# A change to a kernel

A Trainium2 kernel in raw Bass. Each change is traced through the code before it is run; then its result is given, and at the end why.

## The inputs

From the reference program:

~~~python
D_MODEL = 1024
BATCH = 1
SEQ = 512
DEPTH = 2
CHUNK = 64
Q_BLOCK = 128
A_HEADS = 8
A_HEAD_DIM = 64
A_WIDTH = A_HEADS * A_HEAD_DIM
IDX_HEADS = 8
IDX_DIM = 64
TOPK_MAX = 256
B_HEADS = 8
B_Q_LORA = 384
B_KV_LORA = 256
B_NOPE = 64
B_ROPE = 32
B_QK = B_NOPE + B_ROPE
B_V = 64
B_WIDTH = B_HEADS * B_V
ROPE_BASE = 10000.0
REL_BUCKETS = 32
REL_MAX_DIST = 128
D_FF = 2816
CONV_W = 3
EPS = 1e-6
IN_SIZES = (A_WIDTH, A_WIDTH, A_WIDTH,
            IDX_HEADS * IDX_DIM, IDX_DIM, IDX_HEADS,
            B_Q_LORA, B_KV_LORA, B_ROPE,
            D_MODEL, D_MODEL)
IN_COLS = 3 * A_WIDTH + IDX_HEADS * IDX_DIM + IDX_DIM + IDX_HEADS + B_Q_LORA + B_KV_LORA + B_ROPE + 2 * D_MODEL
DEPTH_2 = 1
HEAD_DIM = 64
DIL_PATTERNS = ((128, 1), (512, 4), (2048, 16))
DIL_BLOCK = 128
B_KV_HEADS = 2
B_GROUP = B_HEADS // B_KV_HEADS
CMP_LEN = 32
CMP_STRIDE = 16
CMP_HIDDEN = 128
SEL_BLOCK = 64
SEL_TOPN = 16
SEL_Q_CHUNK = 64
CMP_OVERLAP = (1.0, 2.0, 2.0, 2.0, 1.0)
WIN_LEN = 512
def setup_inputs(seed=0):
    out = dict(first_inputs(seed))
    for name, value in second_inputs(seed + 1).items():
        if name != "x":
            out[name + "_2"] = value
    return out
def setup_inputs(seed=0):
    import zlib
    import numpy as np
    out = dict(_drawn_inputs(seed))
    spreads = {}
    factors = {'rel_bias': 4.186,
     'norm_mix': 2.941,
     'a_q_norm': 8.0,
     'a_k_norm': 8.0,
     'b_cq_norm': 8.0,
     'b_ckv_norm': 8.0,
     'b_q_norm': 8.0,
     'b_k_norm': 8.0,
     'b_gate': 8.0,
     'conv_b': 4.359,
     'norm1_g_2': 8.0,
     'rel_bias_2': 5.532,
     'cmp_k_b1_2': 23.528,
     'cmp_v_b1_2': 64.0,
     'norm2_g_2': 4.819,
     'norm_f_g_2': 7.439}
    for name, (base, spread) in spreads.items():
        noise = np.random.default_rng([zlib.crc32(name.encode()), seed]).standard_normal(out[name].shape)
        drawn = base * np.exp(spread * noise) if base else spread * noise
        out[name] = jnp.asarray(drawn.astype(out[name].dtype))
    for name, factor in factors.items():
        out[name] = (out[name] * factor).astype(out[name].dtype)
    return out
~~~

## The kernel

This version passes the check below. Parts that the changes do not touch are left out, as marked.

~~~python
from contextlib import ExitStack
import numpy as np
import concourse.bass as bass
from concourse import mybir
F32 = mybir.dt.float32
F32R = mybir.dt.float32r
ALU = mybir.AluOpType
ACT = mybir.ActivationFunctionType
P = 128
S = 512
D = 1024
DC = D // P
LAYERS = 2
HEADS = 8
HD = 64
# ... lines 16 to 18 left out
QK, ROPE = 96, 32
FF = 2816
FC = FF // P
QB = S // P
# ... lines 23 to 29 left out
WT = 8
RING = 4
SPLIT = 2
HALVES = ((0, 12), (12, 10))
ARENA = 62
WIN = 2 * P * 2 + P
# ... lines 36 to 56 left out
C_ONE = 128
# ... lines 58 to 61 left out
C_EPS = C_VALID + 1
C_PERM = C_EPS + 1
C_COS = C_PERM + P
# ... lines 65 to 74 stand in the diff
INDEX = [(b, h) for b in range(1, QB) for h in range(HEADS)]
BESIDE_INDEX = [("cq", 0), ("cq", 1), ("cq", 2), ("ckv", 0), ("ckv", 1), ("qa", 0), ("qa", 1), ("qa", 2), ("qa", 3)]
INDEX_COUNT = (4, 4, 2, 2, 2, 2, 2, 3, 3)
# ... lines 78 to 83 left out
ROW_NORMS = ("lat", "b", "qk")
ROW_STAT = dict(lat=1, qk=0, b=1)
SPREADS_B = [(k, c) for c in range(4) for k in ("qn", "kn", "qr", "kr") if c < 2 or k[1] == "n"]
# ... lines 87 to 103 stand in the diff
        t += gates + projections if j else projections + gates
    t += [(("out", j), "v") for j in range(DC)]
    for part, (first, n) in enumerate(HALVES):
        t += [(("up", j), "v") for j in range(2 * first, 2 * (first + n))]
        t += [(("down", part, j), "v") for j in range(DC)]
# ... lines 109 to 118 stand in the diff
    t += [(("out", j), "v") for j in range(DC)]
    for part, (first, n) in enumerate(HALVES):
        for j in range(first, first + n):
# ... lines 122 to 136 left out
MIX, FFN = 0, 1
# ... lines 138 to 152 left out
class Section:
    def __init__(self, sem, name, passes, tiles, items):
        self.items = items
# ... lines 156 to 158 left out
        for n, (key, eng) in enumerate(tiles):
# ... lines 160 to 166 left out
        self.groups = len([0 for n in range(self.pairs) if closes(items[2 * n])])
        self.tile_done = sem(name + "tile_done")
        self.taken = {"v": sem(name + "tile_taken_v"), "a": sem(name + "tile_taken_a")}
# ... lines 170 to 177 left out
    def tile_no(self, key):
        return self.index[key]
    def wait_done(self, eng, L, key):
        eng.wait_ge(self.tile_done, L * self.tiles + self.index[key] + 1)
    def wait_taken(self, eng, L, key):
        who, c = self.release[self.index[key]]
        eng.wait_ge(self.taken[who], L * self.count[who] + c)
def cols(ap, first, n=1):
    return ap[:, first:first + n]
def two_blocks_kernel(nc, x_t, stream, par1, par2, consts, rows32, rows8, tables, spread, out_t, rows, scratch):
    with ExitStack() as ctx:
        def sb(name, shape, dt=F32):
            return ctx.enter_context(nc.sbuf_tensor(name, shape, dt))
        def sem(name):
            return ctx.enter_context(nc.semaphore(name))
        ring = sb("weight_ring", [P, RING, WT * P])
        w_hi = sb("w_hi", [P, SPLIT, WT * P], F32R)
        w_lo = sb("w_lo", [P, SPLIT, WT * P], F32R)
        x = sb("x", [P, DC, S])
        cst = sb("cst", [P, C_N])
# ... lines 198 to 205 left out
        work = sb("work", [P, 6, S])
# ... lines 207 to 212 left out
        psum = [ctx.enter_context(nc.psum_tensor(f"out_tile{i}", [P, S], F32)) for i in range(4)]
        turn = [ctx.enter_context(nc.psum_tensor(f"turned{i}", [P, S], F32)) for i in range(2)]
        stat = [ctx.enter_context(nc.psum_tensor(f"stat{i}", [P, S], F32)) for i in range(2)]
        def chunks(first, n):
            return arena[:, first:first + n, :]
        def parts(hi, lo, step=1):
            def at(k, cols=slice(0, S), rows=slice(0, P)):
# ... lines 220 to 222 left out
        qa, ka, va, vb = chunks(0, 4), chunks(4, 4), chunks(8, 4), chunks(12, 4)
        h_mix = parts(24, 54)
        qn, qr, kn, kr = chunks(16, 4), chunks(20, 2), chunks(32, 4), chunks(22, 2)
        turned1 = chunks(54, 2 * SLOTS)
        strips = chunks(24, 8)
        qi, ki = chunks(32, 4), chunks(36, 1)
        misc, kr_all = chunks(37, 1), chunks(38, 1)
        rows_hi = arena_r[:, 39, :]
        cq, ckv = parts(40, 43), parts(46, 48)
# ... lines 232 to 241 left out
        aq, ak, av, bq = chunks(0, 4), chunks(4, 4), chunks(8, 4), chunks(12, 4)
        kc, vc = parts(32, 34), parts(36, 38)
# ... lines 244 to 246 left out
        ksl, kw, v2 = chunks(47, 2), chunks(49, 2), chunks(51, 2)
# ... lines 248 to 256 left out
        ones = cols(cst, C_ONE, P)
# ... lines 258 to 260 left out
        wi = small[:, 0:32].rearrange("p (b h) -> p b h", h=HEADS)
        negmax, rsum, rinv = small[:, 32:40], small[:, 40:48], small[:, 48:56]
        top8 = small[:, 56:64]
        A = Section(sem, "one_", LAYERS, plan_first(), ITEMS_1)
        B = Section(sem, "two_", 1, plan_second(), ITEMS_2)
        norms = Norms(sem)
        landed = [sem(f"weights_landed{i}") for i in range(RING)]
# ... lines 268 to 280 left out
        strips_ready = sem("strips_ready")
        maskb_ready = sem("maskb_ready")
# ... lines 283 to 288 stand in the diff
        row_square = sem("row_square")
        row_used = sem("row_used")
# ... lines 291 to 303 left out
        weights_hi = sem("weights_hi")
        weights_split = sem("weights_split")
# ... lines 306 to 325 left out
        def plain(eng):
            eng.sem_inc(waited, 1)
        @block.sync
        def _(sp):
            total = LAYERS * W1_TILES + W2_TILES
            for i in range(XPARTS):
                part = slice(i * DC // XPARTS, (i + 1) * DC // XPARTS)
                sp.dma_start(x[:, part, :], x_t[:, part, :]).then_inc(load_x[i], 16)
                if i == 1:
                    sp.dma_start(cst[:, 0:C_COS], consts[:, 0:C_COS]).then_inc(load_first, 16)
# ... lines 336 to 350 left out
        def _(pe):
            state = {"block": 0, "begin": False}
            def matmul(out, lhs, rhs, start, stop, **kw):
                for n, (l, r) in enumerate(((lhs[1], rhs[0]), (lhs[0], rhs[1]), (lhs[0], rhs[0]))):
                    ins = pe.matmul(out, l, r, start=start and n == 0, stop=stop and n == 2, **kw)
                    if state["begin"]:
                        ins.then_inc(weights_begun, 1)
                        state["begin"] = False
                return ins
            def stage(sec, L, tiles, base):
                def weight(i=None, per=0, wide=1):
                    b = state["block"]
                    state["block"] += wide
                    n, at = b // WT, slice(b % WT * P, (b % WT + wide) * P)
# ... lines 365 to 377 left out
                def linear(key, rhs, nk, m=P, ready=None, signal=h_ready):
                    ps = bank(key)
                    for k in range(nk):
                        w = weight()
                        if ready is not None:
                            pe.wait_ge(signal, ready + (k + 1))
                        ins = matmul(ps[0:m, :], (w[0][:, 0:m], w[1][:, 0:m]), rhs(k), start=(k == 0), stop=(k == nk - 1))
                    ins.then_inc(sec.tile_done, 1)
                def linear_pair(keys, rhs, nk, ready=None, signal=h_ready, beside={}, used=False):
                    banks = [bank(key) for key in keys]
                    for k in range(nk):
                        if k in beside:
                            beside[k]()
                        for ps in banks:
                            w = weight()
                            if ready is not None and ps is banks[0]:
                                pe.wait_ge(signal, ready + (k + 1))
                            ins = matmul(ps[:, :], w, rhs(k), start=(k == 0), stop=(k == nk - 1))
                            if k == nk - 1:
                                ins.then_inc(sec.tile_done, 1)
                        if used and k < nk - 1:
                            ins.then_inc(h_used, 1)
                def token_major(name, lhs, nk, width=S, beside=None):
                    for k in range(nk):
                        if beside is not None and k in beside:
                            beside[k]()
                        w = weight(wide=4)
                        for b in range(QB):
                            ps = bank((name, b)) if k == 0 else psum[sec.tile_no((name, b)) % 4]
                            ins = matmul(ps[:, 0:width], lhs(k, slice(b * P, (b + 1) * P)), [part[:, 0:width] for part in w], start=(k == 0),
                                         stop=(k == nk - 1))
                            if k == nk - 1:
                                ins.then_inc(sec.tile_done, 1)
# ... lines 411 to 440 left out
                def spread_rows(key, norm):
# ... lines 442 to 449 left out
                    for rows, start in ((rows_hi, True), (rows_lo, False)):
                        g = slice(64 * c, 64 * c + 64) if kind in ("qr", "kr") else slice(32 * c, 32 * c + 4)
                        at = dict(ka=P, kn=P, qr=2 * P, kr=3 * P).get(kind, 0)
# ... lines 453 to 456 left out
                def attention(score, values, turned, keys, beside={}):
                    items, group = sec.items, 0
                    for i in range(sec.pairs + LAG_PV):
# ... lines 460 to 465 left out
                        if LAG_TURN <= i < sec.pairs + LAG_TURN:
                            for n in (2 * (i - LAG_TURN), 2 * (i - LAG_TURN) + 1):
# ... lines 468 to 470 left out
                                for k in range(keys(items[n])[0]):
                                    width = keys(items[n])[1]
# ... lines 473 to 475 left out
                        if i >= LAG_PV:
                            m = i - LAG_PV
                            pair = items[2 * m:2 * m + 2]
                            _, _, b = pair[0]
                            pe.wait_ge(sec.turn_taken, L * sec.turns + 2 * m + 2)
                            if opens(pair[0]) and group >= 2:
                                pe.wait_ge(sec.pv_taken, L * sec.groups + group - 1)
                            nk, width = keys(pair[0])
# ... lines 484 to 503 left out
            with pe.Fori(0, LAYERS) as L:
                state["block"] = 0
                weight, bank, lines, token_major, norm_sum, attention, linear_tiles, sums = stage(A, L, W1_TILES, 0)
                linear, linear_pair = lines
                latent_sums, head_sums, rope_sums, spread_rows = sums
                linear_pair((("qi", 0), ("qi", 1)), h_mix, DC, ready=L * 5 * DC, beside={2: lambda: norm_sum(L, MIX)},
# ... lines 510 to 517 stand in the diff
                for b in range(QB):
# ... lines 519 to 525 stand in the diff
                        latent_sums("cq", QLC, 0)
                    for q in index_batch(n):
                        b, h = INDEX[q]
                        r = slice(h % 2 * HD, h % 2 * HD + HD)
                        pe.matmul(bank(("idx", b, h))[:, 0:(b + 1) * P], qi[r, h // 2, b * P:(b + 1) * P],
                                  ki[r, 0, 0:(b + 1) * P], start=True, stop=True).then_inc(A.tile_done, 1)
# ... lines 532 to 535 left out
                    if key == ("qa", 3):
                        spread_rows("ckv", "lat")
                for key, lhs in ((("krr",), ident), (("krp",), perm)):
# ... lines 539 to 545 stand in the diff
                for r in range(2):
                    linear(("uqr", r), cq, QLC)
                head_sums("qa", 2, 0, True, False)
# ... lines 549 to 583 left out
                def pads_over():
                    A.wait_done(pe, L, ("vb", QB - 1))
                    for _ in range(W1_BLOCKS["pad"] // WT):
# ... lines 587 to 593 stand in the diff
                    plain(pe)
                def values_over():
                    A.wait_taken(pe, L, ("vb", QB - 1))
                    plain(pe)
                def score1(banks, pair):
                    kind, h, b = pair[0]
                    keys, queries = slice(0, (b + 1) * P), slice(b * P, (b + 1) * P)
                    if kind == "b":
# ... lines 602 to 605 left out
                        for e in range(2):
                            at = (h + e) % 4 * ROPE
# ... lines 608 to 619 left out
                    if (h, b) == (0, 1):
                        pe.wait_ge(selected, L * (QB - 1) + QB - 1)
# ... lines 622 to 639 left out
                for part, (first, n) in enumerate(HALVES):
                    n0 = A.tile_no(("up", 2 * first))
                    v0, at = A.release[n0][1], state["block"]
# ... lines 643 to 647 left out
                    with pe.Fori(1 - part, n // 2) as i:
                        for s in (0, 2):
                            pe.wait_ge(A.taken["v"], L * A.count["v"] + i * 4 + (v0 + s - 3))
# ... lines 651 to 660 left out
                pe.wait_ge(A.taken["a"], L * A.count["a"] + A.count["a"])
                pe.wait_ge(A.taken["v"], L * A.count["v"] + A.count["v"] - 2)
                pe.wait_ge(A.turn_taken, L * A.turns + A.turns)
            state["block"] = 0
            weight, bank, lines, token_major, norm_sum, attention, linear_tiles, _ = stage(B, 0, 0, LAYERS * W1_TILES)
# ... lines 666 to 679 stand in the diff
                    matmul(ps[:, 0:64].rearrange("p (g n) -> p g n", n=32), w, both(src, at), start=(k == 0), stop=False,
                           skip_group_check=True)
# ... lines 682 to 687 stand in the diff
            matmul(ps[:, 0:64], w2k, gelu(0, slice(0, 64)), start=True, stop=True).then_inc(B.tile_done, 1)
            ps = bank(("vcmp",))
            pe.wait_ge(gelu_done, 2)
            for g in range(2):
                ins = matmul(ps[:, g * HD:(g + 1) * HD], gelu(1, slice(g * 32, g * 32 + P)), [w[:, 0:HD] for w in w2v],
# ... lines 693 to 702 stand in the diff
            token_major("av", h_mix, DC)
            for c in range(4):
                linear(("bq", c), h_mix, DC)
            B.wait_taken(pe, 0, ("bq", 3))
            B.wait_taken(pe, 0, ("vcmp",))
# ... lines 708 to 735 left out
            for part, (first, n) in enumerate(HALVES):
                n0 = B.tile_no(("gate", first))
                v0, a0, at = B.release[n0 + 1][1] - 1, B.release[n0][1] - 1, state["block"]
                pe.wait_ge(B.taken["v"], v0)
# ... lines 740 to 744 left out
                with pe.Fori(1 - part, n // 2) as i:
                    for s in (0, 2):
                        pe.wait_ge(B.taken["a"], i * 2 + (a0 + s // 2 - 1))
                        pe.wait_ge(B.taken["v"], i * 2 + (v0 + s // 2 - 1))
# ... lines 749 to 759 left out
        def _(act):
# ... lines 761 to 769 left out
            def load_strips(dst, t, signal):
                act.wait_ge(rows_out, 16 * (t + 1))
                row = P * (WIN - 1)
                src = bass.AP(tensor=scratch.tensor, offset=t * HEADS * row + P - 1,
# ... lines 774 to 807 left out
            def norm_upper(base, dst, used=None, last=None):
                for k in range(DC):
# ... lines 810 to 815 left out
                    act.activation(dst(k)[0], turn[k % 2][:, :], ACT.Copy).then_inc(normed_hi, 1)
            def p1col(L, c):
                return p1[:, bass.ds(L * PC_N + c, 1)]
            def take(sec, L, key, dst, rows=P):
                act.activation(dst, psum[sec.tile_no(key) % 4][0:rows, :], ACT.Copy).then_inc(sec.taken["a"], 1)
            def attention(sec, L, turned, width):
                items = sec.items
                for n in range(len(items) + 2 * LAG_TURN):
                    if n < len(items):
                        sec.wait_taken(act, L, ("score",) + items[n])
# ... lines 826 to 829 left out
                    if n >= 2 * LAG_TURN:
# ... lines 831 to 834 left out
                        act.wait_ge(sec.turn_done, L * len(items) + m + 1)
# ... lines 836 to 850 left out
            with act.Fori(0, LAYERS) as L:
                def take_tile(key, dst, rows=P):
                    A.wait_done(act, L, key)
                    take(A, L, key, dst, rows)
                def square_and_take(key, dst):
                    A.wait_done(act, L, key)
                    row_square_of(L, key, psum[A.tile_no(key) % 4][:, :])
                    take(A, L, key, dst)
                root(L, MIX)
# ... lines 860 to 867 stand in the diff
                        count = L * (QLC + KVLC) + m * QLC + k + 1
                        act.wait_ge(latent_raw, count)
                        act.activation(dst(k)[0], latent_bank(name, k), ACT.Copy).then_inc(latent_hi, 1)
# ... lines 871 to 884 left out
                for r in range(2):
                    A.wait_done(act, L, ("uqr", r))
                    act.activation(qr[:, r, :], psum[A.tile_no(("uqr", r)) % 4][:, :], ACT.Copy).then_inc(rope_raw, 1)
# ... lines 888 to 901 left out
                for b in range(QB):
                    take_tile(("va", b), va[:, b, :])
# ... lines 904 to 913 stand in the diff
                norm_upper(L * 3 * DC + DC, h_ffn)
                for j in range(DC):
                    for g, name in ((1, "gb"), (0, "ga")):
# ... lines 917 to 920 left out
                        act.activation(work[:, 2 * (j % 2) + g, :], psum[A.tile_no((name, j)) % 4][:, :], ACT.Sigmoid,
                                       bias=p1[:, bass.ds(c, 1)]).then_inc(A.taken["a"], 1)
# ... lines 923 to 930 left out
                for part, (first, n) in enumerate(HALVES):
                    n0 = A.tile_no(("up", 2 * first))
                    v0 = A.release[n0][1]
                    with act.Fori(0, n // 2) as i:
                        for s in range(4):
# ... lines 936 to 940 left out
                            if s >= 2:
                                g = 2 * (s - 2) + 1
                                act.wait_ge(A.taken["v"], L * A.count["v"] + i * 4 + (v0 + g))
                                act.activation(work[:, s + 2, :], work[:, g, :], ACT.Silu).then_inc(silu_done, 1)
# ... lines 945 to 950 left out
            norm_upper(LAYERS * 3 * DC, h_mix, LAYERS * 2 * (DC - 1), lambda: B.wait_done(act, 0, ("aq", 1)))
# ... lines 952 to 957 left out
            B.wait_done(act, 0, ("kcmp",))
            act.activation(k_cmp[:, 0, 0:64], psum[B.tile_no(("kcmp",)) % 4][:, 0:64], ACT.Copy)\
               .then_inc(B.taken["a"], 1)
            B.wait_done(act, 0, ("vcmp",))
            act.activation(v_cmp[0:NCMP, 0, 0:P], psum[B.tile_no(("vcmp",)) % 4][0:NCMP, 0:P], ACT.Copy)\
# ... lines 963 to 992 left out
        def _(dve):
            def took(ins, sec):
                ins.then_inc(sec.taken["v"], 1)
            def tile(sec, L, key):
                sec.wait_done(dve, L, key)
                return psum[sec.tile_no(key) % 4]
# ... lines 999 to 1057 left out
                    took(dve.tensor_tensor(qi[:, c, :], tile(A, L, ("qi", c))[:, :], scale, ALU.mult), A)
# ... lines 1059 to 1078 left out
            def attention(sec, L, bias, width, gate, target, beside):
                items, group = sec.items, 0
                for i in range(sec.pairs + LAG_PV):
# ... lines 1082 to 1091 left out
                    if 1 <= i <= sec.pairs:
# ... lines 1093 to 1098 left out
                        if kind == "cmp" and b == 0:
                            dve.drain()
                            ins = dve.tensor_tensor(rinv[:, c:c + 2], rinv[:, c:c + 2],
# ... lines 1102 to 1109 left out
                    if i >= LAG_PV and closes(items[2 * (i - LAG_PV)]):
                        m = i - LAG_PV
                        kind, h, _ = items[2 * m]
                        dve.wait_ge(sec.pv_done, L * sec.pairs + m + 1)
                        split(stat[group % 2][:, :], target(kind, h // 2)).then_inc(sec.pv_taken, 1)
# ... lines 1115 to 1138 left out
            for twice in range(2):
                dve.tensor_tensor(pos[:, 1, :, twice], p2[:, P2_POS:P2_POS + 16], pos[:, 0, :, twice].bitcast(F32),
                                  ALU.subtract)
            with dve.Fori(0, LAYERS) as L:
# ... lines 1143 to 1148 stand in the diff
                def add_index(n):
                    for q in index_batch(n):
                        b, h = INDEX[q]
# ... lines 1152 to 1180 left out
                def latent_input(name, n, column, dst):
                    m, factor = ("cq", "ckv").index(name), spread_wait(L, name)
                    for k in range(n + 1):
                        if k < n:
# ... lines 1185 to 1187 left out
                            ins = dve.scalar_tensor_tensor(out=latent_bank(name, k), in0=chunk, scalar=p1col(L, column + k),
# ... lines 1189 to 1193 left out
                        if k >= 1:
                            hi, lo = dst(k - 1)
                            dve.wait_ge(latent_hi, L * (QLC + KVLC) + m * QLC + k)
                            ins = dve.tensor_tensor(lo, latent_bank(name, k - 1), hi.bitcast(F32), ALU.subtract)
# ... lines 1198 to 1227 left out
                def apply_two(keys, count):
                    for name, c in keys:
                        dst = buffers[name][:, c, :]
# ... lines 1231 to 1252 left out
                for j in range(DC):
# ... lines 1254 to 1262 left out
                    split(work[:, 4, :], merged(j)).then_inc(merged_done, 1)
# ... lines 1264 to 1297 left out
                    ps = tile(B, 0, ("aq", c))[:, :]
                    took(dve.scalar_tensor_tensor(out=aq[:, c, :], in0=ps, scalar=-HD ** -0.5, in1=scale, op0=ALU.mult,
                                                  op1=ALU.mult), B)
            scale = inverse_root(LAYERS, MIX)
            norm_input(LAYERS * 3 * DC, lambda k: cols(p1, LAYERS * PC_N + k), scale, h_mix, scale_queries)
# ... lines 1303 to 1323 stand in the diff
                cb = work[:, e, 200:201]
                dve.tensor_tensor(cb, ps[:, 64:65], cols(p2, b1), ALU.add)
# ... lines 1326 to 1334 left out
                dve.tensor_scalar(th, th, 1.0, 0.5, ALU.add, ALU.mult)
                dve.drain()
# ... lines 1337 to 1345 stand in the diff
                took(dve.tensor_copy(gates[:, b, :], ps[:, 256:280]), B)
            for c in range(2, 4):
                took(dve.tensor_scalar(aq[:, c, :], tile(B, 0, ("aq", c))[:, :], -HD ** -0.5, None, ALU.mult), B)
            for c in range(4):
                took(dve.tensor_copy(ak[:, c, :], tile(B, 0, ("ak", c))[:, :]), B)
            for b in range(QB):
                took(dve.tensor_copy(av[:, b, :], tile(B, 0, ("av", b))[:, :]), B)
            for c in range(4):
                took(dve.tensor_scalar(bq[:, c, :], tile(B, 0, ("bq", c))[:, :], -HD ** -0.5, None, ALU.mult), B)
# ... lines 1355 to 1359 left out
            def gate2(item):
# ... lines 1361 to 1363 left out
                at = 3 * h + ("cmp", "sel", "win").index(kind)
# ... lines 1365 to 1377 left out
            for part, (first, n) in enumerate(HALVES):
                n0 = B.tile_no(("gate", first))
                a0 = B.release[n0][1] - 1
                with dve.Fori(0, n // 2) as i:
                    for s in (1, 3):
                        dve.wait_ge(B.tile_done, i * 4 + (n0 + s + 1))
                        dve.wait_ge(B.taken["a"], i * 2 + (a0 + s // 2 + 1))
# ... lines 1385 to 1390 left out
            last = inverse_root(LAYERS + 1, MIX)
            for k in range(DC):
                dve.scalar_tensor_tensor(out=arena[:, k, :], in0=x[:, k, :], scalar=cols(p2, P2_NF + k),
                                         in1=last, op0=ALU.mult, op1=ALU.mult)\
# ... lines 1395 to 1414 stand in the diff
            def normalise(sec, L, n, gate):
                kind, h, b = sec.items[n]
                pool.wait_ge(sec.inverse_ready, L * sec.pairs + n // 2 + 1)
                plain(pool)
# ... lines 1419 to 1425 stand in the diff
            pool.wait_ge(load_first, 16)
            with pool.Fori(0, LAYERS) as L:
# ... lines 1428 to 1434 left out
                pool.wait_ge(maskb_ready, L * 2 + 1)
                plain(pool)
# ... lines 1437 to 1442 stand in the diff
                    pool.sem_inc(weights_split, 1)
                for n in range(0, A.turns, 2):
# ... lines 1445 to 1448 left out
                    if n == A.turns // 4 + 2:
                        pool.wait_ge(strips_in, L * 16 + 16)
                        plain(pool)
                        pool.memset(strips[0:64, :, S - 64:S], BIG).then_inc(strips_ready, 1)
                    normalise(A, L, n, None)
# ... lines 1454 to 1465 stand in the diff
                    normalise(B, 0, n, None)
                    continue
# ... lines 1468 to 1470 left out
                at = 3 * h + ("cmp", "sel", "win").index(kind)
# ... lines 1472 to 1493 left out
    for half in range(2):
# ... lines 1495 to 1532 left out
def _blocks(w, order="col", width=P):
    k = w.shape[0] // P
    n = -(-w.shape[1] // width)
    out = np.zeros((n, k, P, P), w.dtype)
    for j in range(n):
        part = w[:, j * width:(j + 1) * width]
        out[j, :, :, :part.shape[1]] = part.reshape(k, P, part.shape[1])
    if order == "row":
        out = out.transpose(1, 0, 2, 3)
    return out.reshape(n * k, P, P)
def _paired(blocks, k):
    first = blocks[:2 * k].reshape(2, k, P, P).transpose(1, 0, 2, 3).reshape(-1, P, P)
    return np.concatenate([first, blocks[2 * k:]])
# ... lines 1546 to 1554 left out
    for at, n in HALVES:
# ... lines 1556 to 1559 left out
def _twice(w):
    return np.concatenate([w, w], axis=1)
def _columns(v):
    return v.reshape(-1, P).T
def _stream(a):
    parts = []
    for l in range(LAYERS):
        z = a["w_in"][l]
# ... lines 1568 to 1575 stand in the diff
        parts += [_blocks(ukv[:, :, 0].reshape(KVL, -1)), np.zeros((W1_BLOCKS["fill"], P, P), z.dtype)]
        parts += [_blocks(ka), _blocks(va, "row"), _blocks(ukv[:, :, 1].reshape(KVL, -1), "row")]
        parts += [np.zeros((W1_BLOCKS["pad"], P, P), z.dtype)]
        parts += [_merge(_blocks(a["w_proj_a"][l]), _blocks(a["w_proj_b"][l]), _blocks(ga), _blocks(gb))]
        up = a["w_up"][l]
        parts += [_paired(_blocks(a["w_out"][l]), DC)] + _ffn(up[:, :FF], up[:, FF:], a["w_down"][l])
# ... lines 1582 to 1593 stand in the diff
    b = np.concatenate(parts)
    assert b.shape[0] == WT * (LAYERS * W1_TILES + W2_TILES)
    return np.ascontiguousarray(b.reshape(-1, WT, P, P).transpose(0, 2, 1, 3)).reshape(-1, P, WT * P)
def _parameters(a):
    p = np.zeros((P, LAYERS, PC_N), np.float32)
    for l in range(LAYERS):
# ... lines 1600 to 1605 left out
        for gain, plain, turned in ((a["b_q_norm"][l], PC_BQ, PC_BQR), (a["b_k_norm"][l], PC_BK, PC_BKR)):
            q[:, plain], q[:, turned] = np.tile(gain[:HD], 2), np.tile(gain[HD:], 4)
# ... lines 1608 to 1617 left out
def kernel(**inputs):
# ... lines 1619 to 1638 left out
    scratch = nc.dram_tensor("bias_rows", (3, HEADS, P * (WIN - 1)), F32, kind="Internal").ap()
    rows = nc.dram_tensor("bias_kept", (3 * HEADS, WIN), F32, kind="Internal").ap()
# ... lines 1641 to 1644 left out
~~~

## The check

Each version is built for the chip and then run in the instruction-level simulator with its race detector on. The run must end, and the outputs must be finite and agree with the reference within bounds. A version can fail by a data race, a semaphore race, a deadlock, NaN or inf, wrong values, a read of memory that it has not written, or a refusal by the build. The simulator fills memory that was never written with NaN and refuses most reads of bytes that still belong to an earlier tile.

## Change 1, to the kernel above

~~~diff
--- before.py
+++ after.py
@@ -65,10 +65,10 @@
 C_SIN = C_COS + S
 C_CMP = C_SIN + S
 C_N = C_CMP + QB * 32
-W1_BLOCKS = dict(qi=32, misc=8, ki=8, cq=24, ckv=16, qa=32, uqr=6, uqn=12, kn=8, fill=6, ka=32, va=32, vb=8, pad=16, merge=192,
+W1_BLOCKS = dict(qi=32, misc=8, cq=24, ckv=16, qa=32, uqr=6, uqn=12, kn=8, fill=6, ka=32, va=32, vb=8, pad=24, merge=192,
                  out=64, up=352, down=176)
 W1_TILES = sum(W1_BLOCKS.values()) // WT
-W2_BLOCKS = dict(aq0=16, kc=16, vc=16, w1=32, w2=2, padw=6, ksl=16, kw=16, v2=32, aq=16, ak=32, av=32, bq=32, out=64,
+W2_BLOCKS = dict(aq0=16, kc=8, vc=8, ksl=8, kw=8, w1=32, v2=32, w2=2, padw=6, aq=16, ak=32, av=32, bq=32, out=64,
                  up=352, down=176, pad=8)
 W2_TILES = sum(W2_BLOCKS.values()) // WT
 assert W1_TILES % RING == 0 and W2_TILES % RING == 0
@@ -87,17 +87,19 @@
 SPREADS_A = [(k, c) for c in range(4) for k in ("qa", "ka")]
 SPREADS = ["cq", "ckv"] + SPREADS_B + SPREADS_A
 SPREAD_AT = {k: n for n, k in enumerate(SPREADS)}
+NONE = 3
+V2 = 2 * P + 24
 def index_batch(n):
     return range(sum(INDEX_COUNT[:n]), sum(INDEX_COUNT[:n + 1]))
 def plan_first():
-    t = [(("qi", c), "v" if c < 2 else "a") for c in range(4)] + [(("misc",), "a"), (("ki",), "a"), (("wi",), "v")]
+    t = [(("qi", c), "v" if c < 2 else "a") for c in range(4)] + [(("misc",), "a"), (("wi",), "v")]
     for n, key in enumerate(BESIDE_INDEX):
         t += [(key, "a")] + [(("idx",) + INDEX[q], "v") for q in index_batch(n)]
     t += [(("krr",), "v"), (("krp",), "v")] + [(("uqr", r), "v") for r in range(2)]
     t += [(("qn", 0), "a")] + [(("qp", r), "v") for r in range(2)] + [(("qn", c), "a") for c in range(1, 4)]
     t += [(("kn", c), "a") for c in range(4)] + [(("ka", c), "a") for c in range(4)]
     t += [(("va", b), "a") for b in range(QB)] + [(("vb", b), "a") for b in range(QB)]
-    t += [(("none", n), "a") for n in range(2)]
+    t += [(("none", n), "a") for n in range(NONE)]
     t += attention_tiles(ITEMS_1)
     for j in range(DC):
         projections, gates = [(("pb", j), "v"), (("pa", j), "v")], [(("gb", j), "a"), (("ga", j), "a")]
@@ -109,10 +111,8 @@
     return t
 def plan_second():
     t = [(("aq", c), "v") for c in range(2)]
-    t += [(("kc", g), "v") for g in range(2)] + [(("vc", g), "v") for g in range(2)]
-    t += [(("hk",), "v"), (("hv",), "v"), (("kcmp",), "a"), (("vcmp",), "a")]
-    t += [(("ksl", g), "v") for g in range(2)] + [(("kw", g), "v") for g in range(2)]
-    t += [(("v2", b), "v") for b in range(QB)]
+    t += [((name,), "v") for name in ("kc", "vc", "ksl", "kw", "hk", "hv")]
+    t += [(("v2", b), "v") for b in range(QB)] + [(("kcmp",), "a"), (("vcmp",), "a")]
     t += [(("aq", c), "v") for c in range(2, 4)] + [(("ak", c), "v") for c in range(4)]
     t += [(("av", b), "v") for b in range(QB)] + [(("bq", c), "v") for c in range(4)]
     t += attention_tiles(ITEMS_2)
@@ -283,6 +283,8 @@
         latent_raw = sem("latent_raw")
         latent_hi = sem("latent_hi")
         index_relu = sem("index_relu")
+        index_keys = sem("index_keys")
+        blocks_ready = sem("blocks_ready")
         selected = sem("selected")
         rope_raw = sem("rope_raw")
         rope_ready = sem("rope_ready")
@@ -510,8 +512,7 @@
                             used=True)
                 pe.wait_ge(rows_ready, len(bias_parts))
                 linear_pair((("qi", 2), ("qi", 3)), h_mix, DC, ready=L * 5 * DC + DC)
-                linear(("misc",), h_mix, DC, m=96)
-                linear(("ki",), h_mix, DC)
+                linear(("misc",), h_mix, DC)
                 ps = bank(("wi",))
                 A.wait_taken(pe, L, ("misc",))
                 plain(pe)
@@ -519,7 +520,7 @@
                     ins = pe.transpose(ps[:, b * 32:(b + 1) * 32], misc[0:32, 0, b * P:(b + 1) * P], ident[0:32, 0:32])
                 ins.then_inc(A.tile_done, 1)
                 A.wait_taken(pe, L, ("qi", 1))
-                A.wait_taken(pe, L, ("ki",))
+                pe.wait_ge(index_keys, L + 1)
                 for n, key in enumerate(BESIDE_INDEX):
                     linear(key, h_mix, DC)
                     if key == ("ckv", 0):
@@ -539,7 +540,7 @@
                     ps = bank(key)
                     plain(pe)
                     for i in range(4):
-                        ins = pe.matmul(ps[32 * i:32 * i + 32, :], lhs[64:96, 64:96], misc[64:96, 0, :], start=True,
+                        ins = pe.matmul(ps[32 * i:32 * i + 32, :], lhs[32:64, 32:64], misc[32:64, 0, :], start=True,
                                         stop=True)
                     ins.then_inc(A.tile_done, 1)
                 pe.wait_ge(latent_ready, L * 2 + 1)
@@ -587,7 +588,7 @@
                         weight(wide=WT)
                         state["begin"] = False
                         pe.nop().then_inc(weights_begun, 1)
-                    for _ in range(2):
+                    for _ in range(NONE):
                         pe.nop().then_inc(A.tile_done, 1)
                 def spreads_over():
                     pe.wait_ge(spread_taken, L * len(SPREADS) + len(SPREADS))
@@ -666,14 +667,14 @@
             linear, linear_pair = lines
             linear_pair((("aq", 0), ("aq", 1)), h_mix, DC, ready=LAYERS * 5 * DC,
                         beside={2: lambda: norm_sum(LAYERS, MIX)}, used=True)
-            linear_pair((("kc", 0), ("kc", 1)), h_mix, DC, ready=LAYERS * 5 * DC + DC)
-            for g in range(2):
-                linear(("vc", g), h_mix, DC)
+            linear_pair((("kc",), ("vc",)), h_mix, DC, ready=LAYERS * 5 * DC + DC)
+            for name in ("ksl", "kw"):
+                linear((name,), h_mix, DC)
             def both(src, at):
                 return [arena_r[:, first:first + 2, at:at + 32] for first in src]
-            for key, src, last in ((("hk",), (32, 34), ("kc", 1)), (("hv",), (36, 38), ("vc", 1))):
+            for n, (key, src) in enumerate(((("hk",), (32, 34)), (("hv",), (36, 38)))):
                 ps = bank(key)
-                B.wait_taken(pe, 0, last)
+                pe.wait_ge(blocks_ready, n + 1)
                 for k in range(16):
                     w = weight()
                     at = 2 * k % 16 * 32 + 2 * k // 16
@@ -682,6 +683,7 @@
                     ins = matmul(ps[:, 64:66], w, (pos[:, 0, k, :], pos[:, 1, k, :]), start=False, stop=(k == 15),
                                  skip_group_check=True)
                 ins.then_inc(B.tile_done, 1)
+            token_major("v2", h_mix, DC, V2)
             w2k, w2v = weight(), weight()
             ps = bank(("kcmp",))
             pe.wait_ge(gelu_done, 1)
@@ -693,10 +695,6 @@
                              start=True, stop=True)
             ins.then_inc(B.tile_done, 1)
             weight(wide=W2_BLOCKS["padw"])
-            for name in ("ksl", "kw"):
-                for g in range(2):
-                    linear((name, g), h_mix, DC)
-            token_major("v2", h_mix, DC, 2 * P + 24)
             for name, first in (("aq", 2), ("ak", 0)):
                 for c in range(first, 4):
                     linear((name, c), h_mix, DC)
@@ -860,8 +858,10 @@
                 norm_upper(L * 3 * DC, h_mix, L * 2 * (DC - 1), lambda: A.wait_done(act, L, ("qi", 1)))
                 for c in range(2, 4):
                     take_tile(("qi", c), qi[:, c, :])
-                take_tile(("misc",), misc[0:96, 0, :], 96)
-                take_tile(("ki",), ki[:, 0, :])
+                A.wait_done(act, L, ("misc",))
+                both = psum[A.tile_no(("misc",)) % 4]
+                act.activation(misc[0:HD, 0, :], both[0:HD, :], ACT.Copy)
+                act.activation(ki[HD:P, 0, :], both[HD:P, :], ACT.Copy).then_inc(A.taken["a"], 1)
                 def latent_upper(name, n, dst):
                     m = ("cq", "ckv").index(name)
                     for k in range(n):
@@ -904,10 +904,10 @@
                 load_strips(strips, 0, strips_in)
                 for b in range(QB):
                     take_tile(("vb", b), vb[:, b, :])
-                A.wait_done(act, L, ("none", 1))
+                A.wait_done(act, L, ("none", NONE - 1))
                 A.wait_taken(act, L, ("vb", QB - 1))
                 plain(act)
-                for _ in range(2):
+                for _ in range(NONE):
                     act.sem_inc(A.taken["a"], 1)
                 attention(A, L, turned1, lambda item: (item[2] + 1) * P)
                 load_table(ACT.Sigmoid)
@@ -1143,6 +1143,9 @@
                 scale = inverse_root(L, MIX)
                 norm_input(L * 3 * DC, lambda k: p1col(L, PC_MIX + k), scale, h_mix,
                            lambda kept: scale_index_queries(L, kept), mix_rstd[:, 0, :])
+                A.wait_taken(dve, L, ("misc",))
+                plain(dve)
+                dve.tensor_copy(ki[0:HD, 0, :], ki[HD:P, 0, :]).then_inc(index_keys, 1)
                 weights = tile(A, L, ("wi",))[:, 0:QB * 32].rearrange("p (b h) -> p b h", h=32)[:, :, 0:HEADS]
                 took(dve.tensor_scalar(wi, weights, HEADS ** -0.5 * HD ** -0.5, None, ALU.mult), A)
                 dve.drain()
@@ -1303,21 +1306,35 @@
             for e in range(2):
                 for part in gelu(e):
                     dve.memset(part.bitcast(F32), 0.0)
-            for name, buf in (("kc", kc), ("vc", vc)):
+            lower, upper = slice(0, HD), slice(HD, P)
+            def both_halves(name, dst):
+                ps = tile(B, 0, (name,))
+                for g, half in enumerate((lower, upper)):
+                    for to in (lower, upper):
+                        ins = dve.tensor_copy(dst(g)[to], ps[half, :])
+                took(ins, B)
+            def split_blocks(buf, src):
                 for g in range(2):
-                    ps = tile(B, 0, (name, g))
                     places = []
                     for part in buf(g):
                         part = part.rearrange("p (r n) -> p r n", n=32)
                         places.append([part[0:HD], part[HD:P, 0:15, :], part[HD:P, 15:16, 0:31]])
-                    src = ps[:, :].rearrange("p (n r) -> p r n", r=16)
-                    sources = [src[0:HD], src[HD:P, 1:16, :], src[HD:P, 0:1, 1:32]]
+                    tokens = src(g).rearrange("p (n r) -> p r n", r=16)
+                    sources = [tokens[0:HD], tokens[HD:P, 1:16, :], tokens[HD:P, 0:1, 1:32]]
                     for p, q in zip(places[0], sources):
                         dve.tensor_copy(p, q)
                     dve.drain()
-                    for n, (p, h, q) in enumerate(zip(places[1], places[0], sources)):
+                    for p, h, q in zip(places[1], places[0], sources):
                         ins = dve.tensor_tensor(p, q, h.bitcast(F32), ALU.subtract)
-                    took(ins, B)
+                ins.then_inc(blocks_ready, 1)
+            both_halves("kc", lambda g: work[:, g, :])
+            both_halves("vc", lambda g: work[:, 2 + g, :])
+            dve.drain()
+            split_blocks(kc, lambda g: work[:, g, :])
+            both_halves("ksl", lambda g: ksl[:, g, :])
+            both_halves("kw", lambda g: kw[:, g, :])
+            split_blocks(vc, lambda g: work[:, 2 + g, :])
+            dve.drain()
             for e, (key, b1) in enumerate(((("hk",), P2_B1K), (("hv",), P2_B1V))):
                 ps = tile(B, 0, key)
                 u, t, th = (work[:, e, c:c + 64] for c in (0, 64, 128))
@@ -1337,9 +1354,6 @@
                 dve.tensor_tensor(t, th, u, ALU.mult)
                 dve.drain()
                 split(t, gelu(e, slice(0, 64))).then_inc(gelu_done, 1)
-            for name, buf in (("ksl", ksl), ("kw", kw)):
-                for g in range(2):
-                    took(dve.tensor_copy(buf[:, g, :], tile(B, 0, (name, g))[:, :]), B)
             for b in range(QB):
                 ps = tile(B, 0, ("v2", b))
                 dve.tensor_copy(v2[:, b // 2, b % 2 * 256:b % 2 * 256 + 256], ps[:, 0:256])
@@ -1395,20 +1409,27 @@
                    .then_inc(out_ready, 1)
         @block.gpsimd
         def _(pool):
-            def split_upper(number, s, arrived, begun=None):
+            whole, values, two = (WT, P), (WT // 4, V2), (2, P)
+            def blocks_of(tile, used):
+                n, width = used
+                space = WT * P // n if used == values else P
+                return tile.rearrange("p (w c) -> p w c", c=space)[:, 0:n, 0:width]
+            def split_upper(number, s, arrived, begun=None, used=whole):
                 pool.wait_ge(landed[s], arrived)
                 pool.wait_ge(weights_begun, (number if begun is None else begun) + 1)
                 plain(pool)
-                pool.tensor_tensor(w_hi[:, s % SPLIT, :].rearrange("p (w c) -> p w c", c=P),
-                                   ring[:, s, :].rearrange("p (w c) -> p w c", c=P),
-                                   ones.unsqueeze(1).to_broadcast([P, WT, P]), ALU.mult).then_inc(weights_hi, 1)
-            def split_lower(number, s):
+                n, width = used
+                pool.tensor_tensor(blocks_of(w_hi[:, s % SPLIT, :], used), blocks_of(ring[:, s, :], used),
+                                   cols(cst, C_ONE).unsqueeze(1).to_broadcast([P, n, width]), ALU.mult)\
+                    .then_inc(weights_hi, 1)
+            def split_lower(number, s, used=whole):
                 pool.wait_ge(weights_hi, number + 1)
-                pool.tensor_tensor(w_lo[:, s % SPLIT, :], ring[:, s, :], w_hi[:, s % SPLIT, :].bitcast(F32),
-                                   ALU.subtract).then_inc(weights_split, 1)
-            def split_tile(number, s, arrived):
-                split_upper(number, s, arrived)
-                split_lower(number, s)
+                pool.tensor_tensor(blocks_of(w_lo[:, s % SPLIT, :], used), blocks_of(ring[:, s, :], used),
+                                   blocks_of(w_hi[:, s % SPLIT, :].bitcast(F32), used), ALU.subtract)\
+                    .then_inc(weights_split, 1)
+            def split_tile(number, s, arrived, used=whole):
+                split_upper(number, s, arrived, used=used)
+                split_lower(number, s, used)
             def group(number, turn):
                 for s in range(RING):
                     split_tile(number + s, s, turn * 16 + 16)
@@ -1419,7 +1440,7 @@
                 part = prob(n, NCMP if kind == "cmp" else (b + 1) * P)
                 pool.tensor_scalar(part, part, rinv[:, n % 8:n % 8 + 1], 1.0 if gate is None else gate, ALU.mult,
                                    ALU.mult).then_inc(sec.prob_even, 1)
-            before = -(-sum(W1_BLOCKS[k] for k in ("qi", "misc", "ki", "cq", "ckv", "qa", "ka", "va", "uqr", "uqn", "kn", "fill", "vb")) // WT)
+            before = -(-sum(W1_BLOCKS[k] for k in ("qi", "misc", "cq", "ckv", "qa", "ka", "va", "uqr", "uqn", "kn", "fill", "vb")) // WT)
             pads = W1_BLOCKS["pad"] // WT
             early, go_on = before // RING * RING, before + pads
             assert go_on % RING == RING - SPLIT
@@ -1437,6 +1458,7 @@
                 pool.memset(maskb[0:64, S - 64:S], BIG).then_inc(maskb_ready, 1)
                 for n in range(early, before):
                     split_tile(*place(n))
+                pool.wait_ge(weights_split, L * W1_TILES + before)
                 for n in range(before, go_on):
                     pool.wait_ge(landed[n % RING], place(n)[2])
                     pool.sem_inc(weights_hi, 1)
@@ -1454,12 +1476,15 @@
                 with pool.Fori((go_on + SPLIT) // RING, W1_TILES // RING) as i:
                     group(L * W1_TILES + i * RING, L * (W1_TILES // RING) + i)
             first, last = LAYERS * W1_TILES, LAYERS * W1_TILES + W2_TILES - W2_BLOCKS["pad"] // WT
-            ready = first + sum(W2_BLOCKS[k] for k in ("aq0", "kc", "vc", "w1", "w2", "padw", "ksl", "kw", "v2", "aq", "ak", "av",
+            ready = first + sum(W2_BLOCKS[k] for k in ("aq0", "kc", "vc", "ksl", "kw", "w1", "v2", "w2", "padw", "aq", "ak", "av",
                                                        "bq")) // WT + 1
-            with pool.Fori(first // RING, ready // RING) as i:
-                group(i * RING, i)
-            for n in range(ready // RING * RING, ready):
-                split_tile(n, n % RING, 16 * (n // RING + 1))
+            at, used = 0, {}
+            for k, blocks in W2_BLOCKS.items():
+                for n in range(at // WT, (at + blocks) // WT if k != "w2" else at // WT + 1):
+                    used[first + n] = values if k == "v2" else two if k == "w2" else whole
+                at += blocks
+            for n in range(first, ready):
+                split_tile(n, n % RING, 16 * (n // RING + 1), used[n])
             for n in range(0, B.turns, 2):
                 kind, h, b = B.items[n]
                 if kind == "A":
@@ -1568,8 +1593,8 @@
         sizes = (512, 512, 512, 512, 64, 8, QL, KVL, ROPE, D, D)
         qa, ka, va, qi, ki, wi, cq, ckv, kr, ga, gb = np.split(z, np.cumsum(sizes)[:-1], axis=1)
         mixed = np.zeros((D, P), z.dtype)
-        mixed[:, 0:8], mixed[:, 64:96] = wi, kr
-        parts += [_paired(_blocks(qi[:, :2 * P]), DC), _paired(_blocks(qi[:, 2 * P:]), DC), _blocks(mixed), _blocks(_twice(ki)), _blocks(cq), _blocks(ckv), _blocks(qa)]
+        mixed[:, 0:8], mixed[:, 32:64], mixed[:, 64:128] = wi, kr, ki
+        parts += [_paired(_blocks(qi[:, :2 * P]), DC), _paired(_blocks(qi[:, 2 * P:]), DC), _blocks(mixed), _blocks(cq), _blocks(ckv), _blocks(qa)]
         uq = a["b_w_uq"][l].reshape(QL, HEADS, QK)
         parts += [_blocks(uq[:, :, HD:].reshape(QL, -1)), _blocks(uq[:, :, :HD].reshape(QL, -1))]
         ukv = a["b_w_ukv"][l].reshape(KVL, HEADS, 2, HD)
@@ -1582,12 +1607,11 @@
     z = a["w_in_2"][0]
     sizes = (512, 512, 512, 512, 128, 128, 128, 128, 128, 128, 24)
     aq, ak, av, bq, kc, vc, ksl, vsl, kw, vw, gl = np.split(z, np.cumsum(sizes)[:-1], axis=1)
-    def groups(w):
-        return np.concatenate([_blocks(_twice(w[:, g * HD:(g + 1) * HD])) for g in range(2)])
     w2k, w2v = a["cmp_k_w2_2"][0], a["cmp_v_w2_2"][0]
-    parts += [_paired(_blocks(aq[:, :2 * P]), DC), _paired(groups(kc), DC), groups(vc), a["cmp_k_w1_2"][0].reshape(16, P, P), a["cmp_v_w1_2"][0].reshape(16, P, P)]
+    parts += [_paired(_blocks(aq[:, :2 * P]), DC), _paired(_blocks(np.concatenate([kc, vc], axis=1)), DC)]
+    parts += [_blocks(ksl), _blocks(kw), a["cmp_k_w1_2"][0].reshape(16, P, P), a["cmp_v_w1_2"][0].reshape(16, P, P)]
+    parts += [_blocks(np.concatenate([vsl, vw, gl, np.zeros((D, P), z.dtype)], axis=1), "row")]
     parts += [_twice(w2k)[None], _twice(w2v)[None], np.zeros((W2_BLOCKS["padw"], P, P), z.dtype)]
-    parts += [groups(ksl), groups(kw), _blocks(np.concatenate([vsl, vw, gl, np.zeros((D, P), z.dtype)], axis=1), "row")]
     parts += [_blocks(aq[:, 2 * P:]), _blocks(ak), _blocks(av, "row"), _blocks(bq), _paired(_blocks(np.roll(a["w_out_2"][0], -D // 2, axis=0)), DC)]
     parts += _ffn(a["w_gate_2"][0], a["w_up_2"][0], a["w_down_2"][0])
     parts += [np.zeros((W2_BLOCKS["pad"], P, P), z.dtype)]
~~~

### Trace

1. The diff in order.
 - Block tables: W1 loses `ki`, pad 16→24. W2 reorders and halves `kc, vc, ksl, kw`.
 - `plan_first`: no `ki` tile, three `none` tiles. `plan_second`: 14 opening tiles, formerly 18.
 - New semaphores `index_keys`, `blocks_ready`.
 - PE, layers: `misc` at 128 rows, an `index_keys` wait, krr/krp on rows 32:64, three `none` nops.
 - PE, second section: `kc`/`vc` pair, single `ksl`, `kw`, `blocks_ready` waits, `v2` before `kcmp`.
 - ACT: two copies out of the `misc` bank; `NONE` increments.
 - DVE: ki half copy; `both_halves`, `split_blocks` through `work`.
 - Pool: shaped splits, a `weights_split` wait, unrolled W2 prefix.
 - Host stream: matching order.

2. W1 total: qi..vb is 32+8+24+16+32+6+12+8+6+32+32+8 = 216, plus 24+192+64+352+176 = 1024 blocks, so 128 tiles, a multiple of 4. `before` = 27, pads = 3, `go_on` = 30, and 30 % 4 = 2 = `RING - SPLIT`. Merge begins at block 240, as before the change. `va` starts at 176 and `vb` at 208, so `wide=4` never crosses a tile. The assert holds.

3. W2: 16+8+8+8+8+32+32+2+6 = 120; +16+32+32+32 = 232; +64+352+176+8 = 832, 104 tiles. `ready` = 256+29+1 = 286, 286 % 4 = 2; formerly 290 % 4 = 2. The ring phase of the unseen tail is kept.

4. Tile numbers in section one. One `a` tile goes and one `a` tile comes, so attention tiles keep number and bank. The middle tiles shift one bank through `tile_no`. For the first score tile F, F-4 is `vb` 3, and F-3..F-1 are the three `none`. ACT waits for `("none", NONE - 1)` and for its own `vb` release before three `sem_inc`; PE issues three nops. Counts agree.

5. Does the index product see whole ki? Host columns are wi 0:8, kr 32:64, ki 64:128. ACT copies bank rows 0:64 to `misc[0:HD]` and rows 64:128 to `ki[HD:P]`; the increment sits on the second copy. The Trainium skill states ScalarE is strict FIFO, so the first copy precedes it. DVE waits for that release, copies `ki[HD:P]` to `ki[0:HD]`, and increments `index_keys`. PE waits for `L + 1`: 1, then 2. Both row ranges `r` are written.

6. Can that wait close a cycle? DVE waits for `misc` after norm_input and qi 0, 1. PE's `misc` is tile 4, needing tile 0, taken by DVE beforehand. PE then issues `wi` (tile 5, needing tile 1), then waits for `index_keys`, which DVE raises before taking `wi`. No cycle. Layer 1: ACT rewrites ki only after a new PE `misc` tile, behind all old index matmuls, and PE had waited for DVE's copy. Closed.

7. krr/krp: `misc[32:64]` with `lhs[32:64, 32:64]` has both operands at partition 32, outputs at 32i. Ident is the same block. `perm` must repeat every 32 for the rotary heads packed four to a tile; its host construction is left out. `misc[64:96]` is no longer written; no printed line reads it.

8. Pool around the pads. `range(early, before)` was empty (28, 28) and is now 24, 25, 26. These follow `pool.wait_ge(maskb_ready, L * 2 + 1)`. Could that wait depend on tiles 24..26, the last `va` half and `vb`? The producer of the first `maskb_ready` increment is left out, so this cannot be followed; nothing printed makes it depend on `va`. The sequencer increments for 27..29 could otherwise overtake `split_lower`'s; the added wait for `weights_split >= L * W1_TILES + before` (27, 155) orders them, and `weights_hi` with them. PE's `pads_over` gives three `weights_begun`.

9. Pool shapes. `values` = (2, 280): space 512, slices of 280 columns in each half tile, exactly what `part[:, 0:width]` reads for `V2`. `used`: v2 is blocks 80..111, tiles 10..13. w2 sets tile 14 to `two`, then `padw` at 114 runs `range(14, 15)` and sets it back to `whole`. Is that a fault? The whole tile landed and splitting all of it yields the same two weights. Harmless. The [P,1] column of ones broadcasts to [P,n,width]; all operands are SBUF, legal on Pool. `16 * (n // RING + 1)` equals group's `turn * 16 + 16`.

10. Stream order: aq0, paired kc/vc, ksl, kw, two w1, v2, w2k, w2v, padw, aq, matching PE's `weight()` calls. v2 concatenates 408 columns, four blocks per k in row order.

11. DVE, second section. `kc` group g sits in PSUM rows 64g:64g+64; `both_halves` copies it to both halves of `work[:, g, :]`, vc to 2 and 3. A drain precedes `split_blocks`. Upper sources are `tokens[HD:P, 1:16]` and `[0:1, 1:32]`, the former one-token shift. The subtract has two SBUF inputs starting at the same partition. Release order kc, vc, ksl, kw, hk, hv, v2 matches the plan. Gelu's reuse of `work` follows a drain.

12. PE against DVE: hk is tile 6, needing kc (2); hv tile 7 needing vc (3). `blocks_ready` reaches 1 after kc's split; then ksl and kw are taken, already computed by PE; then 2. v2 (8..11) needs ksl, kw, hk, hv; DVE takes hv once ACT has served the gelu. kcmp (12) needs v2 0, which DVE takes after gelu. PE's w2 waits come after. No cycle. Fourteen against eighteen tiles keeps bank phase modulo 4 in attention and FFN.

13. Earlier writes of `ksl`, `kw` (chunks 47..50) and `v2` (51, 52): could they land on gelu inputs still due at `kcmp`? kc and vc begin at 32..39, and the gelu placement is left out; no printed overlap exists. Older layer readers on PE precede the new tiles. `bq` 3's release still covers ksl, kw and v2 before attention.

14. Weighing: no certain fault follows from the printed lines. The leading residual risk is the position of tiles 24..26 behind `maskb_ready`, a possible deadlock; second is an unseen alias. The riskiest new access is the half copy of ki, closed by `pe.wait_ge(index_keys, L + 1)`. The forecast is a pass.

Verdict before the run: it passes the check (chance of passing: 75 in 100).

### Result

The version passed the check. It also gave the right result on a Trainium2 chip.

## Why change 1 passed

A near version failed with a semaphore race:

~~~text
SemaphoreRace: SP (I-15077) waits for semaphore $173 weights_split >= 27, which can be met by Pool (I-14363) (incremented it to 27) and also by Pool (I-14366) (incremented it to 28): on hardware the wait may pass after either.
~~~

From that version to this one:

~~~diff
--- before.py
+++ after.py
@@ -1459,4 +1459,5 @@
                 for n in range(early, before):
                     split_tile(*place(n))
+                pool.wait_ge(weights_split, L * W1_TILES + before)
                 for n in range(before, go_on):
                     pool.wait_ge(landed[n % RING], place(n)[2])
~~~

The place that could most easily break is the hand-over on Pool from real splits to padding increments. `before` is 216/8 = 27 and `early` is 24, so `range(early, before)` now splits tiles 24, 25 and 26. Formerly the sum with `ki` was 224, giving 28 and an empty range.

The last `split_lower` raises `weights_split` when its `tensor_tensor` completes; the following `pool.sem_inc(weights_split, 1)` is a bare increment. The Trainium skill's PSUM page says a sequencer-only instruction waits for earlier ones to be dispatched, not completed. So the padding increment could be counted before tile 26's split has landed.

The line `pool.wait_ge(weights_split, L * W1_TILES + before)` holds the padding back until the count is 27 (155 in the second layer).

The near version differs by that line alone. Its message has SP's wait for `weights_split >= 27` met by I-14363, which raised it to 27, and by I-14366, which raised it to 28. Those are likely tile 26's lower split and the first padding increment; the message gives only ids and values. The rule comes from the message and that page. Before the change, `range(early, before)` was empty, so no `split_tile` stood directly before these increments: the wait on `maskb_ready` and the `memset` of `maskb` did. How the earlier splits were ordered before them lies outside the printed lines.

The trace in hindsight. Step 8 decided it: it named the overtaking of `split_lower` by the padding increments and the added wait that orders them, with 27 and 155 right. The totals in steps 2 and 3 (1024 and 832 blocks, 128 and 104 tiles) recount correctly. Step 14 ranked the ki copy as the riskiest new access, while the near version failed at step 8's place. Steps 7, 8 and 13 rested on left-out lines: the `perm` construction, the first `maskb_ready` increment and the gelu placement. The passing check and the right result on the chip settle those doubts for this version: no deadlock, no wrong `perm` values and no harmful overlap appeared.

To carry over. When a change to block counts puts engine instructions directly before bare sequencer increments of the same semaphore, check that a wait for the engine's last increment or an explicit drain stands between them, or that the bare increments are ordered after the waits which the engine's increments are to meet.
